# Trunk block: bidirectional gated recurrence, delta-rule heads, gated feed-forward, final norm

A Trainium2 kernel in Tile, and a series of changes to it. Each change is traced through the code, then its result is given.

The kernel normalises and transposes four 128-token chunks into `hh` and `hl`, then runs twelve recurrent blocks in `rg_group`, which leave their results in the `yr` tiles. Eight delta-rule heads follow in four groups of two: `dn_front` makes keys, queries and values, `dn_mats` the decayed triangular matrices `na`, `dn_inverse` their inverses, `dn_state` the chunk recurrence and `dn_out` the `ydn` tiles. `dn_inverse` inverts the 32-wide diagonal blocks on the vector engine after a round trip through DRAM, then joins them into 64-wide and 128-wide blocks with matmuls on `pr`, `px`, `pz`, `pr2` and `px2`. The gated recurrent branch `mixs` and the gates `gds` serve to combine both branches before the output projection, the feed-forward part and the final norm. Large working tiles come from the pool `t4`, PSUM banks from the tags `mm`, `ax` and `st`, and waits derived from the tracked reads and writes of each tile order the engines.

## The inputs

The reference program's inputs, by name, type and shape:

~~~text
x: float32 [1, 512, 1024]
mix_norm: float32 [1, 1024]
w_in: float32 [1, 1024, 9248]
rg_conv_w: float32 [1, 4, 1536]
rg_conv_b: float32 [1, 1536]
rg_wa: float32 [1, 2, 12, 128, 128]
rg_ba: float32 [1, 2, 1536]
rg_wx: float32 [1, 2, 12, 128, 128]
rg_bx: float32 [1, 2, 1536]
rg_lambda: float32 [1, 2, 1536]
w_rnn_proj: float32 [1, 1536, 1024]
dn_conv_w: float32 [1, 4, 3072]
dn_a_log: float32 [1, 2, 8]
dn_dt_bias: float32 [1, 2, 8]
dn_norm: float32 [1, 128]
w_dn_proj: float32 [1, 1024, 1024]
w_out: float32 [1, 1024, 1024]
ffn_norm: float32 [1, 1024]
w_gate_up: float32 [1, 1024, 5632]
w_down: float32 [1, 2816, 1024]
final_norm: float32 [1024]
~~~

## The kernel

This version passes the check below.

~~~python
from contextlib import ExitStack
import concourse.bass as bass
import concourse.tile as tile
from concourse import mybir
from concourse._compat import with_exitstack
F32 = mybir.dt.float32
F32R = mybir.dt.float32r
BF16 = mybir.dt.bfloat16
AF = mybir.ActivationFunctionType
ALU = mybir.AluOpType
PSUM = bass.MemoryType.PSUM
DRAM = bass.MemoryType.DRAM
P = 128
D = 1024
S = 512
NT = S // P
KD = D // P
D_RNN = 1536
NB = D_RNN // P
H = 8
DQK = H * P
C_RX, C_RY, C_Q, C_K, C_V, C_Z = 0, 1536, 3072, 4096, 5120, 6144
C_BA, C_G = 7168, 7200
D_FF = 2816
NF = D_FF // P
EPS = 1e-6
@with_exitstack
def trunk(ctx: ExitStack, tc: tile.TileContext, x, mix_norm, w_in, rg_conv_w, rg_conv_b, rg_wa, rg_ba, rg_wx, rg_bx,
          rg_lambda, w_rnn_proj, dn_conv_w, dn_a_log, dn_dt_bias, dn_norm, w_dn_proj, w_out, ffn_norm, w_gate_up,
          w_down, final_norm, out):
    nc = tc.nc
    V, A, G, T = nc.vector, nc.scalar, nc.gpsimd, nc.tensor
    DQ = nc.gpsimd
    cp = ctx.enter_context(tc.tile_pool(name="cp", bufs=1))
    wp = ctx.enter_context(tc.tile_pool(name="wp", bufs=2))
    t2 = ctx.enter_context(tc.tile_pool(name="t2", bufs=12))
    t4 = ctx.enter_context(tc.tile_pool(name="t4", bufs=20))
    dn = ctx.enter_context(tc.tile_pool(name="dn", bufs=1))
    hp = ctx.enter_context(tc.tile_pool(name="hp", bufs=1))
    sp = ctx.enter_context(tc.tile_pool(name="sp", bufs=2))
    dp = ctx.enter_context(tc.tile_pool(name="dp", bufs=2, space=DRAM))
    ps = ctx.enter_context(tc.tile_pool(name="ps", bufs=3, space=PSUM))
    uid = [0]
    def nm(s):
        uid[0] += 1
        return f"{s}{uid[0]}"
    def bank(tag, bufs):
        return ps.tile([P, 512], F32, tag=tag, name=nm(tag), bufs=bufs)
    def mmb():
        return bank("mm", 3)
    def axb():
        return bank("ax", 3)
    def stb():
        return bank("st", 2)
    def two(dt=F32, shape=(P, 512)):
        return t2.tile(list(shape), dt, tag="t2", name=nm("t2_"))
    def four(dt=F32, shape=(P, 2, 512)):
        return t4.tile(list(shape), dt, tag="t4", name=nm("t4_"))
    def small(shape, tag, bufs=2, dt=F32):
        return sp.tile(list(shape), dt, tag=tag, name=nm(tag), bufs=bufs)
    def const(shape, tag, dt=F32):
        return cp.tile(list(shape), dt, tag=tag, name=tag)
    last_table = [None]
    def act(out_, in_, func, **kw):
        if last_table[0] is None:
            i = A.activation(out_, in_, func, **kw)
        else:
            with tc.issue_after(last_table[0]):
                i = A.activation(out_, in_, func, **kw)
        last_table[0] = i.ins
        return i
    def f(ap):
        return ap.bitcast(F32)
    ident = const([P, P], "ident")
    identb = const([P, P], "identb", BF16)
    upi, loi, su, sl = (const([P, P], n) for n in ("upi", "loi", "su", "sl"))
    ones = const([P, P], "ones")
    slr, sur = const([P, P], "slr", F32R), const([P, P], "sur", F32R)
    nmf, nmb = const([P, P], "nmf", BF16), const([P, P], "nmb", BF16)
    eps_t = const([P, 1], "eps_t")
    G.memset(ones, 1.0)
    G.memset(eps_t, EPS)
    for t, pat, cm, op in ((upi, 1, -1, ALU.is_ge), (su, 1, -1, ALU.is_gt), (loi, -1, 1, ALU.is_ge), (sl, -1, 1, ALU.is_gt)):
        G.affine_select(out=t, in_=ones, pattern=[[pat, P]], compare_op=op, fill=0.0, base=0, channel_multiplier=cm)
    V.tensor_tensor(ident, upi, loi, ALU.mult)
    V.tensor_copy(identb, ident)
    V.tensor_copy(slr, sl)
    V.tensor_copy(sur, su)
    V.tensor_scalar(nmf, sl, -1000.0, None, ALU.mult)
    V.tensor_scalar(nmb, su, -1000.0, None, ALU.mult)
    def load_gain(src):
        g = cp.tile([P, D], F32, tag="gain", name=nm("gain"))
        A.dma_start(g, src.partition_broadcast(P))
        return g
    def rms_rstd(src, tag):
        ssq = small([P, 1], "ssq", 4)
        junk = four(shape=(P, D))
        A.activation(junk, src, AF.Square, accum_out=ssq)
        rst = small([P, 1], "rst", 4)
        act(rst, ssq, AF.Sqrt, scale=1.0 / D, bias=eps_t)
        rin = small([P, 1], "rin", 4)
        V.reciprocal(rin, rst)
        return rin
    xs = []
    for c in range(NT):
        xc = four(shape=(P, D))
        A.dma_start(xc, x[0, c * P:(c + 1) * P, :])
        xs.append(xc)
    gain = load_gain(mix_norm[0])
    def norm_transpose(src, gain_, hh, hl, c):
        rin = rms_rstd(src, f"n{c}")
        xn = four(shape=(P, D))
        V.scalar_tensor_tensor(xn, src, rin, gain_, ALU.mult, ALU.mult)
        for g2 in range(2):
            pt = axb()
            for j in range(4):
                kt = 4 * g2 + j
                T.transpose(pt[:, j * P:(j + 1) * P], xn[:, kt * P:(kt + 1) * P], ident)
            pv = pt.rearrange("p (k t) -> p k t", k=4)
            ho = hh[:, 4 * g2:4 * g2 + 4, c * P:(c + 1) * P]
            A.copy(ho, pv)
            V.tensor_tensor(hl[:, 4 * g2:4 * g2 + 4, c * P:(c + 1) * P], pv, f(ho), ALU.subtract)
    hh = hp.tile([P, KD, S], F32R, tag="hh", name="hh1")
    hl = hp.tile([P, KD, S], F32R, tag="hl", name="hl1")
    for c in range(NT):
        norm_transpose(xs[c], gain, hh, hl, c)
    prow = two(shape=(P, 2, P))
    G.memset(prow, 0.0)
    par = const([P, 2, P], "par")
    rows = [(rg_conv_w[0], "k (b p) -> (k b) p", 48), (rg_conv_b, "o (b p) -> (o b) p", 12),
            (rg_ba[0], "d (b p) -> (d b) p", 24), (rg_bx[0], "d (b p) -> (d b) p", 24), (dn_norm, "o (b p) -> (o b) p", 1)]
    r0 = 0
    off = []
    for src, pat, n in rows:
        G.dma_start(prow[r0:r0 + n, 0, :], src.rearrange(pat, p=P))
        off.append(r0)
        r0 += n
    G.dma_start(prow[0:96, 1, :], dn_conv_w[0].rearrange("k (b p) -> (k b) p", p=P))
    G.dma_start(prow[96:120, 1, :], rg_lambda[0].rearrange("d (b p) -> (d b) p", p=P))
    ppar = axb()
    for i in range(2):
        T.transpose(ppar[:, i * P:(i + 1) * P], prow[:, i, :], ident)
    V.tensor_copy(par.rearrange("p a b -> p (a b)"), ppar[:, 0:2 * P])
    O_CW, O_CB, O_BA, O_BX, O_DN = off
    def pcol(i, j):
        return par[:, i, j:j + 1]
    rg_w = lambda k, b: pcol(0, O_CW + 12 * k + b)
    rg_b = lambda b: pcol(0, O_CB + b)
    dn_w = lambda k, b: pcol(1, 24 * k + b)
    zero_t = const([P, 1], "zero_t")
    G.memset(zero_t, 0.0)
    def softplus(dst, src, shape, tag):
        ab = small(shape, tag + "a", 1)
        A.activation(ab, src, AF.Abs)
        e = small(shape, tag + "e", 1)
        act(e, ab, AF.Exp, scale=-1.0)
        w = small(shape, tag + "w", 1)
        V.tensor_scalar(w, e, 1.0, None, ALU.add)
        ln = small(shape, tag + "l", 1)
        act(ln, w, AF.Ln)
        wm = small(shape, tag + "m", 1)
        V.tensor_scalar(wm, w, -1.0, None, ALU.add)
        V.tensor_tensor(wm, e, wm, ALU.subtract)
        V.reciprocal(w, w)
        V.tensor_tensor(wm, wm, w, ALU.mult)
        V.tensor_tensor(ln, ln, wm, ALU.add)
        V.scalar_tensor_tensor(dst, src, 0.0, ln, ALU.max, ALU.add)
    win = w_in[0].rearrange("(k p) n -> p k n", p=P)
    def weights(src, kk, m=P):
        raw = wp.tile([P, 8, P], F32, tag="wraw", name=nm("wraw"), bufs=3)
        hi = wp.tile([P, 8, P], F32R, tag="whi", name=nm("whi"))
        lo = wp.tile([P, 8, P], F32R, tag="wlo", name=nm("wlo"))
        nc.sync.dma_start(raw[:, :kk, :m], src)
        A.copy(hi[:, :kk, :m], raw[:, :kk, :m])
        V.tensor_tensor(lo[:, :kk, :m], raw[:, :kk, :m], f(hi[:, :kk, :m]), ALU.subtract)
        return hi, lo
    def mm3(po, hi, lo, xh, xl, kk, first, last, m=P):
        for k in range(kk):
            T.matmul(po, hi[:, k, :m], xh(k), start=first and k == 0, stop=False)
            T.matmul(po, hi[:, k, :m], xl(k), start=False, stop=False)
        for k in range(kk):
            T.matmul(po, lo[:, k, :m], xh(k), start=False, stop=last and k == kk - 1)
    def in_proj(col, m=P):
        hi, lo = weights(win[:, :, col:col + m], KD, m)
        po = mmb()
        mm3(po[:m, :], hi, lo, lambda k: hh[:, k, :], lambda k: hl[:, k, :], KD, True, True, m)
        return po
    def split(src, pair):
        A.copy(pair[:, 0, :], src)
        V.tensor_tensor(pair[:, 1, :], src, f(pair[:, 0, :]), ALU.subtract)
    def conv(po, w, bias):
        u = two()
        A.activation(u, po, AF.Identity, scale=w(2), bias=bias)
        V.scalar_tensor_tensor(u[:, 2:S], po[:, 0:S - 2], w(0), u[:, 2:S], ALU.mult, ALU.add)
        V.scalar_tensor_tensor(u[:, 1:S], po[:, 0:S - 1], w(1), u[:, 1:S], ALU.mult, ALU.add)
        V.scalar_tensor_tensor(u[:, 0:S - 1], po[:, 1:S], w(3), u[:, 0:S - 1], ALU.mult, ALU.add)
        return u
    dtb = const([P, 16], "dtb")
    alog = const([P, 16], "alog")
    G.dma_start(dtb, dn_dt_bias[0].rearrange("d h -> (d h)").partition_broadcast(P))
    G.dma_start(alog, dn_a_log[0].rearrange("d h -> (d h)").partition_broadcast(P))
    pba = in_proj(C_BA, 32)
    bas = const([32, S], "bas")
    A.copy(bas, pba[:32, :])
    pbt = axb()
    for c in range(NT):
        T.transpose(pbt[:, c * 32:(c + 1) * 32], bas[:, c * P:(c + 1) * P], ident[:32, :32])
    bav = pbt[:, 0:128].rearrange("p (c g) -> p g c", c=NT)
    tg = const([P, 16, NT], "tg")
    V.tensor_tensor(tg, bav[:, 16:32, :], dtb.unsqueeze(2).to_broadcast([P, 16, NT]), ALU.add)
    beta = const([P, 64], "beta")
    bsb = const([P, 16, NT], "bsb")
    V.tensor_copy(bsb, bav[:, 0:16, :])
    act(beta, bsb.rearrange("p a c -> p (a c)"), AF.Sigmoid)
    tgf = tg.rearrange("p a c -> p (a c)")
    lam = const([P, 24], "lam")
    V.tensor_scalar(lam, par[:, 1, 96:120], -1.0, None, ALU.mult)
    spt = const([P, 88], "spt")
    cat = const([P, 88], "cat")
    V.tensor_copy(cat[:, 0:64], tgf)
    V.tensor_copy(cat[:, 64:88], lam)
    softplus(spt, cat, [P, 88], "sp")
    ea = const([P, 16], "ea")
    act(ea, alog, AF.Exp)
    gt = const([P, 64], "gt")
    V.scalar_tensor_tensor(gt.rearrange("p (a c) -> p a c", c=NT), spt[:, 0:64].rearrange("p (a c) -> p a c", c=NT), -1.0,
                           ea.unsqueeze(2).to_broadcast([P, 16, NT]), ALU.mult, ALU.mult)
    rgs = const([P, 24], "rgs")
    V.tensor_scalar(rgs, spt[:, 64:88], -8.0, None, ALU.mult)
    rgt = const([P, 24], "rgt")
    V.tensor_scalar(rgt, rgs, -0.5, None, ALU.mult)
    gh, gl = const([P, 64], "gh", F32R), const([P, 64], "gl", F32R)
    V.tensor_copy(gh, gt)
    V.tensor_tensor(gl, gt, f(gh), ALU.subtract)
    pg = axb()
    for d, (m1, m2) in enumerate(((upi, sl), (loi, su))):
        T.matmul(pg[:, 32 * d:32 * d + 32], m1, gt[:, 32 * d:32 * d + 32], start=True, stop=True)
        T.matmul(pg[:, 64 + 32 * d:96 + 32 * d], m2, gt[:, 32 * d:32 * d + 32], start=True, stop=True)
    T.matmul(pg[:, 128:192], ones, gt, start=True, stop=True)
    ge = const([P, 3, 64], "ge")
    act(ge.rearrange("p a b -> p (a b)"), pg[:, 0:192], AF.Exp)
    egc, elast, egl = ge[:, 0, :], ge[:, 1, :], ge[:, 2, :]
    negc = const([P, 64], "negc")
    V.tensor_scalar(negc, egc, -1.0, None, ALU.mult)
    wa = rg_wa[0].rearrange("d n k j -> k n d j")
    wx = rg_wx[0].rearrange("d n k j -> k n d j")
    yr = [None] * NB
    def rg_front(b):
        raw = wp.tile([P, 4, P], F32, tag="graw", name=nm("graw"), bufs=1)
        nc.sync.dma_start(raw[:, 0:2, :], wa[:, b])
        nc.sync.dma_start(raw[:, 2:4, :], wx[:, b])
        ghi = wp.tile([P, 4, P], F32R, tag="ghi", name=nm("ghi"), bufs=1)
        glo = wp.tile([P, 4, P], F32R, tag="glo", name=nm("glo"), bufs=1)
        A.copy(ghi, raw)
        V.tensor_tensor(glo, raw, f(ghi), ALU.subtract)
        po = in_proj(C_RX + b * P)
        u = conv(po, lambda k: rg_w(k, b), rg_b(b))
        us = four(F32R)
        split(u, us)
        r, i = four(), four()
        for q in range(4):
            d = q % 2
            pq = axb()
            T.matmul(pq, ghi[:, q, :], us[:, 0, :], start=True, stop=False)
            T.matmul(pq, ghi[:, q, :], us[:, 1, :], start=False, stop=False)
            T.matmul(pq, glo[:, q, :], us[:, 0, :], start=False, stop=True)
            dst = (r if q < 2 else i)[:, d, :]
            act(dst, pq, AF.Sigmoid, bias=pcol(0, (O_BA if q < 2 else O_BX) + 12 * d + b))
        V.tensor_tensor(i, i, u.unsqueeze(1).to_broadcast([P, 2, S]), ALU.mult)
        return r, i
    def rg_exp(b, r):
        a, th = four(), four()
        for d in range(2):
            act(a[:, d, :], r[:, d, :], AF.Exp, scale=rgs[:, 12 * d + b:12 * d + b + 1])
        for d in range(2):
            act(th[:, d, :], r[:, d, :], AF.Tanh, scale=rgt[:, 12 * d + b:12 * d + b + 1])
        return a, th
    def rg_rest(b, iu, a, th):
        act(th, th, AF.Sqrt)
        V.scalar_tensor_tensor(th, a, 1.0, th, ALU.add, ALU.mult)
        V.tensor_tensor(th, th, iu, ALU.mult)
        hs = four()
        V.tensor_tensor_scan(hs[:, 0, :], a[:, 0, :], th[:, 0, :], 0.0, ALU.mult, ALU.add)
        V.tensor_tensor_scan(hs[:, 1, ::-1], a[:, 1, ::-1], th[:, 1, ::-1], 0.0, ALU.mult, ALU.add)
        V.tensor_tensor(hs[:, 0, :], hs[:, 0, :], hs[:, 1, :], ALU.add)
        return hs
    def rg_out(b, hs):
        po = in_proj(C_RY + b * P)
        gy = two()
        act(gy, po, AF.Gelu_apprx_tanh)
        V.tensor_tensor(gy, hs[:, 0, :], gy, ALU.mult)
        y = four(F32R)
        split(gy, y)
        yr[b] = y
    def rg_group(bs):
        fr = [rg_front(b) for b in bs]
        ex = [rg_exp(b, r) for b, (r, i) in zip(bs, fr)]
        hs = [rg_rest(b, i, a, th) for b, (r, i), (a, th) in zip(bs, fr, ex)]
        for b, h_ in zip(bs, hs):
            rg_out(b, h_)
    mix = [None] * KD
    def gate_tile(col):
        po = in_proj(col)
        g = two()
        act(g, po, AF.Sigmoid)
        return g
    def k_proj(wv, n, kts, acts):
        po = mmb()
        done = 0
        while done < kts:
            kk = min(8 if kts == 8 else 6, kts - done)
            hi, lo = weights(wv[:, done:done + kk, n * P:(n + 1) * P], kk)
            mm3(po, hi, lo, lambda k: acts[done + k][:, 0, :], lambda k: acts[done + k][:, 1, :], kk, done == 0, done + kk == kts)
            done += kk
        return po
    kq = {}
    ktok, vn, osum, ydn = {}, {}, {}, [None] * H
    rn, n2, nq = {}, {}, {}
    def dn_front(g):
        hs_ = (2 * g, 2 * g + 1)
        pre = {}
        for h in hs_:
            for j, c0 in enumerate((C_K, C_Q, C_V)):
                po = in_proj(c0 + h * P)
                blk = (8, 0, 16)[j] + h
                pre[h, j] = conv(po, lambda k: dn_w(k, blk), zero_t)
        vT = {}
        for h in hs_:
            kq[h] = four()
            act(kq[h][:, 0, :], pre[h, 0], AF.Silu)
            act(kq[h][:, 1, :], pre[h, 1], AF.Silu)
            vT[h] = pre[h, 2]
            act(vT[h], pre[h, 2], AF.Silu)
        ssq = small([P, 2, 2, NT], "dssq", 2)
        pv_ = {}
        for hi_, h in enumerate(hs_):
            for j in range(2):
                pt = axb()
                for c in range(NT):
                    T.transpose(pt[:, c * P:(c + 1) * P], kq[h][:, j, c * P:(c + 1) * P], ident)
                junk = two()
                for c in range(NT):
                    A.activation(junk[:, c * P:(c + 1) * P], pt[:, c * P:(c + 1) * P], AF.Square, accum_out=ssq[:, j, hi_, c:c + 1])
                if j == 0:
                    ktok[h] = two()
                    A.copy(ktok[h], pt)
        rt = small([P, 2, 2, NT], "drt", 2)
        act(rt, ssq, AF.Sqrt, bias=eps_t)
        nn = small([P, 8], "n2", 2)
        V.tensor_scalar(nn, ssq[:, 0].rearrange("p h c -> p (h c)"), EPS, None, ALU.add)
        V.reciprocal(nn, nn)
        nq_ = small([P, 2, NT], "nq", 3)
        V.reciprocal(nq_, rt[:, 1])
        V.tensor_scalar(nq_, nq_, float(P) ** -0.5, None, ALU.mult)
        n2[g], nq[g] = nn, nq_
        for hi_, h in enumerate(hs_):
            pt = axb()
            for c in range(NT):
                T.transpose(pt[:, c * P:(c + 1) * P], vT[h][:, c * P:(c + 1) * P], ident)
            vn[h] = two()
            V.tensor_tensor(vn[h].rearrange("p (c d) -> p c d", c=NT), pt.rearrange("p (c d) -> p c d", c=NT),
                            rt[:, 0, hi_, :].unsqueeze(2).to_broadcast([P, NT, P]), ALU.mult)
    sg, kd, na, yinv = {}, {}, {}, {}
    def dn_mats(g):
        hs_ = (2 * g, 2 * g + 1)
        s_ = small([P, 2, 8], "dns", 2)
        bv = beta.rearrange("p (d x) -> p d x", d=2)[:, :, 8 * g:8 * g + 8]
        V.tensor_tensor(s_, bv, n2[g].unsqueeze(1).to_broadcast([P, 2, 8]), ALU.mult)
        sE = small([P, 2, 8], "dnse", 2)
        V.tensor_tensor(sE, s_, elast.rearrange("p (d x) -> p d x", d=2)[:, :, 8 * g:8 * g + 8], ALU.mult)
        sg[g] = s_
        dts = {}
        for d in range(2):
            for h in hs_:
                c0 = 32 * d + 4 * h
                rh, rl = two(F32R), two(F32R)
                mk = (upi if d == 0 else loi).unsqueeze(1).to_broadcast([P, NT, P])
                for r_, g_ in ((rh, gh), (rl, gl)):
                    V.tensor_tensor(r_.rearrange("p (c i) -> p c i", c=NT), mk, f(g_[:, c0:c0 + 4]).unsqueeze(2).to_broadcast([P, NT, P]), ALU.mult)
                pd = axb()
                lt = slr if d == 0 else sur
                T.matmul(pd, lt, rh, start=True, stop=False)
                T.matmul(pd, lt, rl, start=False, stop=False)
                T.matmul(pd.rearrange("p (c i) -> p c i", c=NT), identb, (nmf if d == 0 else nmb).unsqueeze(1).to_broadcast([P, NT, P]),
                         start=False, stop=True)
                dt_ = two()
                act(dt_, pd, AF.Exp)
                dts[d, h] = dt_
        na[g] = dn.tile([P, 2, 2, 8, P], F32, tag="na", name=nm("na"))
        for hi_, h in enumerate(hs_):
            for cc in range(2):
                pk = axb()
                for c2 in range(2):
                    c = 2 * cc + c2
                    T.matmul(pk[:, c2 * 256:(c2 + 1) * 256].rearrange("p (a i) -> p a i", a=2), kq[h][:, 0, c * P:(c + 1) * P],
                             kq[h][:, :, c * P:(c + 1) * P], start=True, stop=True)
                for c2 in range(2):
                    c = 2 * cc + c2
                    for d in range(2):
                        V.scalar_tensor_tensor(na[g][:, :, d, 4 * hi_ + c, :], pk[:, c2 * 256:(c2 + 1) * 256].rearrange("p (a i) -> p a i", a=2),
                                               s_[:, d, 4 * hi_ + c:4 * hi_ + c + 1],
                                               dts[d, h][:, c * P:(c + 1) * P].unsqueeze(1).to_broadcast([P, 2, P]), ALU.mult, ALU.mult)
        for hi_, h in enumerate(hs_):
            kd[h] = four(shape=(P, 2, NT, P))
            for d in range(2):
                for c in range(NT):
                    G.tensor_scalar(kd[h][:, d, c, :], ktok[h][:, c * P:(c + 1) * P], sE[:, d, 4 * hi_ + c:4 * hi_ + c + 1], 1.0, ALU.mult, ALU.mult)
    def dn_inverse(g):
        hs_ = (2 * g, 2 * g + 1)
        sn = dp.tile([4, 2, 8, 32, 32], F32, tag="sn", name=nm("sn"))
        Y = [na[g][:, 0, d] for d in range(2)]
        for b in range(4):
            DQ.dma_start(sn[b].rearrange("d p r c -> r d p c"), na[g][32 * b:32 * b + 32, 0, :, :, 32 * b:32 * b + 32])
        B = four(shape=(P, 32, 32))
        B2 = four(shape=(P, 32, 32))
        for b in range(4):
            DQ.dma_start(B[8 * b:8 * b + 8], sn[b, 0])
            DQ.dma_start(B2[32 + 8 * b:40 + 8 * b], sn[b, 1])
        V.tensor_copy(B[32:64], B2[32:64].rearrange("p r c -> p c r"))
        X = four(shape=(P, 32, 32))
        V.tensor_scalar(X[0:64], B[0:64], -1.0, None, ALU.mult)
        tmp = two(shape=(P, 256))
        for l in range(30, 0, -1):
            n = 31 - l
            tv = tmp[0:64, 0:l * n].rearrange("p (j c) -> p j c", j=l)
            V.tensor_tensor(tv, B[0:64, 0:l, l:l + 1].to_broadcast([64, l, n]), X[0:64, l, l + 1:32].unsqueeze(1).to_broadcast([64, l, n]), ALU.mult)
            V.tensor_tensor(X[0:64, 0:l, l + 1:32], X[0:64, 0:l, l + 1:32], tv, ALU.subtract)
        V.memset(X.rearrange("p r c -> p (r c)")[0:64, 0:1024:33], 1.0)
        XT = B2
        V.tensor_copy(XT[0:64], X[0:64].rearrange("p r c -> p c r"))
        sy = dp.tile([2, 4, 2, 8, 32, 32], F32, tag="sy", name=nm("sy"))
        for d in range(2):
            for z in range(2):
                src = X if z == d else XT
                for b in range(4):
                    DQ.dma_start(sy[z, b, d], src[32 * d + 8 * b:32 * d + 8 * b + 8])
        Z = four(shape=(P, 2, 8, 64))
        G.memset(Z, 0.0)
        for b in range(4):
            DQ.dma_start(na[g][32 * b:32 * b + 32, 0, :, :, 32 * b:32 * b + 32], sy[0, b].rearrange("d p r c -> r d p c"))
            o = 32 * (b % 2)
            DQ.dma_start(Z[32 * b:32 * b + 32, :, :, o:o + 32], sy[1, b].rearrange("d p r c -> r d p c"))
        pr = axb()
        for hi_, h in enumerate(hs_):
            for c in range(NT):
                p8 = 4 * hi_ + c
                for b0 in (0, 2):
                    b1 = b0 + 1
                    for d, (i0, i1) in enumerate(((b0, b1), (b1, b0))):
                        T.matmul(pr[32 * i1:32 * i1 + 32, 32 * p8:32 * p8 + 32], Y[d][32 * i0:32 * i0 + 32, p8, 32 * i1:32 * i1 + 32],
                                 Z[32 * i0:32 * i0 + 32, d, p8, 32 * (i0 % 2):32 * (i0 % 2) + 32], start=True, stop=True,
                                 tile_position=(32 * i0, 32 * i1))
        R = two(shape=(P, 512))
        A.activation(R[:, 0:256], pr[:, 0:256], AF.Copy, scale=-1.0)
        px, pz = axb(), axb()
        for p8 in range(8):
            for b0 in (0, 2):
                b1 = b0 + 1
                for d, (i0, i1) in enumerate(((b0, b1), (b1, b0))):
                    rr = R[32 * i1:32 * i1 + 32, 32 * p8:32 * p8 + 32]
                    yy = Y[d][32 * i1:32 * i1 + 32, p8, 32 * i1:32 * i1 + 32]
                    T.matmul(px[32 * i0:32 * i0 + 32, 32 * p8:32 * p8 + 32], rr, yy, start=True, stop=True, tile_position=(32 * i1, 32 * i0))
                    T.matmul(pz[32 * i1:32 * i1 + 32, 32 * p8:32 * p8 + 32], yy, rr, start=True, stop=True, tile_position=(32 * i1, 32 * i1))
        for b0 in (0, 2):
            b1 = b0 + 1
            for d, (i0, i1) in enumerate(((b0, b1), (b1, b0))):
                A.copy(Y[d][32 * i0:32 * i0 + 32, :, 32 * i1:32 * i1 + 32], px[32 * i0:32 * i0 + 32, 0:256].rearrange("p (a c) -> p a c", c=32))
                o = 32 * (i0 % 2)
                A.copy(Z[32 * i1:32 * i1 + 32, d, :, o:o + 32], pz[32 * i1:32 * i1 + 32, 0:256].rearrange("p (a c) -> p a c", c=32))
        pr2 = axb()
        for hi_, h in enumerate(hs_):
            for c in range(NT):
                p8 = 4 * hi_ + c
                for d, (i0, i1) in enumerate(((0, 64), (64, 0))):
                    T.matmul(pr2[i1:i1 + 64, 64 * p8:64 * p8 + 64], Y[d][i0:i0 + 64, p8, i1:i1 + 64], Z[i0:i0 + 64, d, p8, :],
                             start=True, stop=True, tile_position=(i0, i1))
        R2 = two(shape=(P, 512))
        A.activation(R2, pr2, AF.Copy, scale=-1.0)
        px2 = axb()
        for p8 in range(8):
            for d, (i0, i1) in enumerate(((0, 64), (64, 0))):
                T.matmul(px2[i0:i0 + 64, 64 * p8:64 * p8 + 64], R2[i1:i1 + 64, 64 * p8:64 * p8 + 64], Y[d][i1:i1 + 64, p8, i1:i1 + 64],
                         start=True, stop=True, tile_position=(i1, i0))
        for d, (i0, i1) in enumerate(((0, 64), (64, 0))):
            A.copy(Y[d][i0:i0 + 64, :, i1:i1 + 64], px2[i0:i0 + 64, :].rearrange("p (a c) -> p a c", c=64))
        yinv[g] = Y
    def dn_state(g):
        hs_ = (2 * g, 2 * g + 1)
        Y = yinv[g]
        chains = [(d, hi_) for d in range(2) for hi_ in range(2)]
        st = two()
        seen = {}
        for hi_, h in enumerate(hs_):
            osum[h] = two()
        for step in range(NT):
            cs = {ch: (step if ch[0] == 0 else NT - 1 - step) for ch in chains}
            sl4 = {ch: slice(i * P, (i + 1) * P) for i, ch in enumerate(chains)}
            if step:
                pks = stb()
                for ch in chains:
                    c = cs[ch]
                    T.matmul(pks[:, sl4[ch]], kq[hs_[ch[1]]][:, 0, c * P:(c + 1) * P], st[:, sl4[ch]], start=True, stop=True)
                rhs = two()
                for ch in chains:
                    d, hi_ = ch
                    c, h = cs[ch], hs_[hi_]
                    col = 32 * d + 4 * h + c
                    V.scalar_tensor_tensor(rhs[:, sl4[ch]], pks[:, sl4[ch]], negc[:, col:col + 1], vn[h][:, c * P:(c + 1) * P], ALU.mult, ALU.add)
            py = stb()
            for ch in chains:
                d, hi_ = ch
                c = cs[ch]
                r_ = rhs[:, sl4[ch]] if step else vn[hs_[hi_]][:, c * P:(c + 1) * P]
                T.matmul(py[:, sl4[ch]], Y[d][:, 4 * hi_ + c, :], r_, start=True, stop=True)
            ys = two()
            A.copy(ys, py)
            if step < NT - 1:
                pu = stb()
                for ch in chains:
                    d, hi_ = ch
                    T.matmul(pu[:, sl4[ch]], kd[hs_[hi_]][:, d, cs[ch], :], ys[:, sl4[ch]], start=True, stop=True)
                if step == 0:
                    nst = two()
                    A.copy(nst, pu)
                else:
                    nst = two()
                    for ch in chains:
                        d, hi_ = ch
                        col = 32 * d + 4 * hs_[hi_] + cs[ch]
                        V.scalar_tensor_tensor(nst[:, sl4[ch]], st[:, sl4[ch]], egl[:, col:col + 1], pu[:, sl4[ch]], ALU.mult, ALU.add)
            if step:
                pq = axb()
                for ch in chains:
                    c = cs[ch]
                    T.matmul(pq[:, sl4[ch]], kq[hs_[ch[1]]][:, 1, c * P:(c + 1) * P], st[:, sl4[ch]], start=True, stop=True)
            pi = axb()
            for ch in chains:
                d, hi_ = ch
                T.matmul(pi[:, sl4[ch]], na[g][:, 1, d, 4 * hi_ + cs[ch], :], ys[:, sl4[ch]], start=True, stop=True)
            for ch in chains:
                d, hi_ = ch
                h, c = hs_[hi_], cs[ch]
                col = 32 * d + 4 * h + c
                o = osum[h][:, c * P:(c + 1) * P]
                first = (h, c) not in seen
                seen[h, c] = 1
                if not first:
                    V.tensor_tensor(o, o, pi[:, sl4[ch]], ALU.add)
                    add = o
                else:
                    add = None
                if step:
                    if first:
                        A.copy(o, pi[:, sl4[ch]])
                    V.scalar_tensor_tensor(o, pq[:, sl4[ch]], egc[:, col:col + 1], o, ALU.mult, ALU.add)
                elif first:
                    A.copy(o, pi[:, sl4[ch]])
            if step < NT - 1:
                st = nst
    def dn_out(g):
        hs_ = (2 * g, 2 * g + 1)
        szs = {}
        for h in hs_:
            po = in_proj(C_Z + h * P)
            szs[h] = two()
            act(szs[h], po, AF.Silu)
        so = small([P, 2, NT], "so", 2)
        for hi_, h in enumerate(hs_):
            junk = two()
            for c in range(NT):
                A.activation(junk[:, c * P:(c + 1) * P], osum[h][:, c * P:(c + 1) * P], AF.Square, accum_out=so[:, hi_, c:c + 1])
        V.tensor_tensor(so, so, nq[g], ALU.mult)
        V.tensor_tensor(so, so, nq[g], ALU.mult)
        act(so, so, AF.Sqrt, scale=1.0 / P, bias=eps_t)
        V.reciprocal(so, so)
        V.tensor_tensor(so, so, nq[g], ALU.mult)
        for hi_, h in enumerate(hs_):
            ov = osum[h].rearrange("p (c d) -> p c d", c=NT)
            V.tensor_tensor(ov, ov, so[:, hi_, :].unsqueeze(2).to_broadcast([P, NT, P]), ALU.mult)
            pt = axb()
            for c in range(NT):
                T.transpose(pt[:, c * P:(c + 1) * P], osum[h][:, c * P:(c + 1) * P], ident)
            V.scalar_tensor_tensor(szs[h], pt, pcol(0, O_DN), szs[h], ALU.mult, ALU.mult)
            ydn[h] = four(F32R)
            split(szs[h], ydn[h])
    for t in range(4):
        rg_group([3 * t, 3 * t + 1, 3 * t + 2])
    wr = w_rnn_proj[0].rearrange("(k p) n -> p k n", p=P)
    wd = w_dn_proj[0].rearrange("(k p) n -> p k n", p=P)
    mixs = [four() for _ in range(4)]
    gds = [four() for _ in range(4)]
    def rnn_side(n):
        po = in_proj(C_G + n * P)
        g = two()
        act(g, po, AF.Sigmoid)
        po2 = k_proj(wr, n, NB, yr)
        V.tensor_tensor(mixs[n // 2][:, n % 2, :], po2, g, ALU.mult)
    def dn_gate(n):
        po = in_proj(C_G + D + n * P)
        act(gds[n // 2][:, n % 2, :], po, AF.Sigmoid)
    dn_front(0)
    for g in range(4):
        dn_mats(g)
        dn_inverse(g)
        dn_state(g)
        dn_out(g)
        if g < 3:
            dn_front(g + 1)
        if g == 0:
            for n in range(KD):
                rnn_side(n)
        else:
            for n in range(3 * g - 3, min(3 * g, KD)):
                dn_gate(n)
    mh = []
    for n in range(KD):
        po = k_proj(wd, n, KD, ydn)
        m_ = mixs[n // 2][:, n % 2, :]
        t_ = two()
        V.tensor_tensor(t_, po, gds[n // 2][:, n % 2, :], ALU.mult)
        V.tensor_tensor(t_, t_, m_, ALU.add)
        y = four(F32R)
        split(t_, y)
        mh.append(y)
    x1 = []
    for c in range(NT):
        xc = four(shape=(P, D))
        A.dma_start(xc, x[0, c * P:(c + 1) * P, :])
        x1.append(xc)
    gain2 = load_gain(ffn_norm[0])
    def weights_w(src):
        raw = wp.tile([P, 2, 512], F32, tag="wraw", name=nm("wraw"), bufs=3)
        nc.sync.dma_start(raw, src)
        hi = four(F32R)
        lo = four(F32R)
        A.copy(hi, raw)
        V.tensor_tensor(lo, raw, f(hi), ALU.subtract)
        return hi, lo
    wo = w_out[0].rearrange("(k p) n -> p k n", p=P)
    hh2 = hp.tile([P, KD, S], F32R, tag="hh", name="hh2")
    hl2 = hp.tile([P, KD, S], F32R, tag="hl", name="hl2")
    for half in range(2):
        ws = [weights_w(wo[:, 2 * k2:2 * k2 + 2, half * 512:(half + 1) * 512]) for k2 in range(4)]
        for c in range(NT):
            po = mmb()
            cs_ = slice(c * P, (c + 1) * P)
            for k in range(KD):
                hi, lo = ws[k // 2]
                T.matmul(po, mh[k][:, 0, cs_], hi[:, k % 2, :], start=k == 0, stop=False)
                T.matmul(po, mh[k][:, 0, cs_], lo[:, k % 2, :], start=False, stop=False)
                T.matmul(po, mh[k][:, 1, cs_], hi[:, k % 2, :], start=False, stop=k == KD - 1)
            xv = x1[c][:, half * 512:(half + 1) * 512]
            V.tensor_tensor(xv, po, xv, ALU.add)
            if half:
                norm_transpose(x1[c], gain2, hh2, hl2, c)
    wg = w_gate_up[0].rearrange("(k p) n -> p k n", p=P)
    fa = []
    for n in range(NF):
        pos = []
        for c0 in (n * P, D_FF + n * P):
            hi, lo = weights(wg[:, :, c0:c0 + P], KD)
            po = mmb()
            mm3(po, hi, lo, lambda k: hh2[:, k, :], lambda k: hl2[:, k, :], KD, True, True)
            pos.append(po)
        s_ = two()
        act(s_, pos[0], AF.Silu)
        V.tensor_tensor(s_, s_, pos[1], ALU.mult)
        y = four(F32R)
        split(s_, y)
        fa.append(y)
    gain3 = load_gain(final_norm)
    wdn = w_down[0].rearrange("(k p) n -> p k n", p=P)
    banks = [[(mmb, mmb, mmb, axb, axb, axb, stb, stb)[2 * c + hf]() for hf in range(2)] for c in range(NT)]
    for k in range(NF):
        raw = wp.tile([P, 1024], F32, tag="wraw", name=nm("wraw"), bufs=3)
        nc.sync.dma_start(raw, wdn[:, k, :])
        hi = wp.tile([P, 1024], F32R, tag="whi", name=nm("whi"))
        lo = wp.tile([P, 1024], F32R, tag="wlo", name=nm("wlo"))
        A.copy(hi, raw)
        V.tensor_tensor(lo, raw, f(hi), ALU.subtract)
        for c in range(NT):
            cs_ = slice(c * P, (c + 1) * P)
            for hf in range(2):
                hs_ = slice(hf * 512, (hf + 1) * 512)
                T.matmul(banks[c][hf], fa[k][:, 0, cs_], hi[:, hs_], start=k == 0, stop=False)
                T.matmul(banks[c][hf], fa[k][:, 0, cs_], lo[:, hs_], start=False, stop=False)
                T.matmul(banks[c][hf], fa[k][:, 1, cs_], hi[:, hs_], start=False, stop=k == NF - 1)
    for c in range(NT):
        for hf in range(2):
            xv = x1[c][:, hf * 512:(hf + 1) * 512]
            V.tensor_tensor(xv, banks[c][hf], xv, ALU.add)
        rin = rms_rstd(x1[c], f"f{c}")
        V.scalar_tensor_tensor(x1[c], x1[c], rin, gain3, ALU.mult, ALU.mult)
        nc.sync.dma_start(out[0, c * P:(c + 1) * P, :], x1[c])
_INS = ["x", "mix_norm", "w_in", "rg_conv_w", "rg_conv_b", "rg_wa", "rg_ba", "rg_wx", "rg_bx", "rg_lambda", "w_rnn_proj",
        "dn_conv_w", "dn_a_log", "dn_dt_bias", "dn_norm", "w_dn_proj", "w_out", "ffn_norm", "w_gate_up", "w_down", "final_norm"]
_OUTS = [((1, 512, 1024), "float32")]
def kernel(**inputs):
    import numpy as _np
    import concourse.bacc as _bacc
    import concourse.tile as _tile
    from concourse import mybir as _mybir
    from concourse.bass_utils import run_bass_kernel_spmd as _run
    nc = _bacc.Bacc("TRN2", target_bir_lowering=False, num_devices=1)
    arrays, args = {}, []
    for name in _INS:
        a = _np.ascontiguousarray(inputs[name])
        arrays[f"in_{name}_dram"] = a
        args.append(nc.dram_tensor(f"in_{name}_dram", a.shape, _mybir.dt.from_np(a.dtype), kind="ExternalInput").ap())
    for i, (shape, dtype) in enumerate(_OUTS):
        dt = _mybir.dt.from_np(_np.dtype(dtype))
        args.append(nc.dram_tensor(f"out_{i}_dram", shape, dt, kind="ExternalOutput").ap())
    with _tile.TileContext(nc) as tc:
        trunk(tc, *args)
    r = _run(nc, [arrays], core_ids=[0])
    got = tuple(r.results[0][f"out_{i}_dram"] for i in range(len(_OUTS)))
    return got[0]
~~~

## The check

Each version is built for the chip and then run in the instruction-level simulator with its race detector on. The run must end, and the outputs must be finite and agree with the reference within bounds. A version can fail by a data race (a PSUM bank conflict among them), a semaphore race, a deadlock, NaN or inf, wrong values, a read of memory that it has not written, or a refusal by the build. The simulator fills memory that was never written with NaN and refuses most reads of bytes that still belong to an earlier tile. Tile gives a tile its slot at its first write; tiles of one tag take their slots in the order in which the code first writes them, while other ready work may be reordered; a deadlock over slots is found when the kernel is built.

## Change 1, to the kernel above

~~~diff
--- before.py
+++ after.py
@@ -428,18 +428,20 @@
         V.memset(X.rearrange("p r c -> p (r c)")[0:64, 0:1024:33], 1.0)
         XT = B2
         V.tensor_copy(XT[0:64], X[0:64].rearrange("p r c -> p c r"))
-        sy = dp.tile([2, 4, 2, 8, 32, 32], F32, tag="sy", name=nm("sy"))
+        sy = dp.tile([2, 2, 4, 8, 32, 32], F32, tag="sy", name=nm("sy"))
         for d in range(2):
             for z in range(2):
                 src = X if z == d else XT
-                for b in range(4):
-                    DQ.dma_start(sy[z, b, d], src[32 * d + 8 * b:32 * d + 8 * b + 8])
+                G.dma_start(sy[z, d].rearrange("b p r c -> (b p) r c"), src[32 * d:32 * d + 32])
+        Y = [four(shape=(P, 8, P)) for _ in range(2)]
         Z = four(shape=(P, 2, 8, 64))
         G.memset(Z, 0.0)
-        for b in range(4):
-            DQ.dma_start(na[g][32 * b:32 * b + 32, 0, :, :, 32 * b:32 * b + 32], sy[0, b].rearrange("d p r c -> r d p c"))
-            o = 32 * (b % 2)
-            DQ.dma_start(Z[32 * b:32 * b + 32, :, :, o:o + 32], sy[1, b].rearrange("d p r c -> r d p c"))
+        for d in range(2):
+            G.memset(Y[d], 0.0)
+            for b in range(4):
+                G.dma_start(Y[d][32 * b:32 * b + 32, :, 32 * b:32 * b + 32], sy[0, d, b].rearrange("p r c -> r p c"))
+                o = 32 * (b % 2)
+                G.dma_start(Z[32 * b:32 * b + 32, d, :, o:o + 32], sy[1, d, b].rearrange("p r c -> r p c"))
         pr = axb()
         for hi_, h in enumerate(hs_):
             for c in range(NT):
~~~

The change regroups the sy layout and its DMAs, and makes Y two separate zeroed t4 tiles that receive the inverted diagonal blocks formerly written back into na[g]. Two things are to be checked: whether every block of Y that the pr and pr2 matmuls read holds the value they need, and whether t4's 20 slots cover the two added tiles while yr is still live.

`Y = [four(shape=(P, 8, P)) for _ in range(2)]` rebinds `Y`, until then a view of `na[g]`. The new tiles are written by `G.memset(Y[d], 0.0)` and by DMAs into `Y[d][32 * b:32 * b + 32, :, 32 * b:32 * b + 32]`, the diagonal blocks. The `pr` matmuls read rows 32·i0 and columns 32·i1 with `i0` and `i1` different; for `d` = 0 that begins with rows 0:32, columns 32:64. The coupling values for that block stand in `na[g]`, and no line copies them. `pr` therefore reads 0, and `R`, `px` and `pz` are 0. `pr2` reads the off-diagonal 64-wide block of `Y`, also 0, so `px2` is 0.

Group 0 holds 12 `yr`, 2 `kq`, 2 `kd`, `B`, `B2`, `X` and `Z`: 20 tiles. The two `Y` memsets take slots that `B`, `B2` and `X` give back after the substitution and the `sy` DMAs, none of which waits on `Y`. The slots suffice.

`yinv[g]` is thus only four inverted diagonal blocks. `dn_state` multiplies by it, and tokens in different 32-blocks lose their coupling: the output values are wrong.

Verdict: it gives wrong values.

Result: the version gave wrong values.

~~~text
output 0 (1, 512, 1024): relative error 7.389e-02 (under 2e-2 is asked for); farthest at (0, 240, 100): 2.426766872406006 for 12.016742706298828
~~~

## Change 2, to the kernel above

~~~diff
--- before.py
+++ after.py
@@ -598,20 +598,16 @@
     def dn_gate(n):
         po = in_proj(C_G + D + n * P)
         act(gds[n // 2][:, n % 2, :], po, AF.Sigmoid)
-    dn_front(0)
+    for n in range(KD):
+        rnn_side(n)
     for g in range(4):
+        dn_front(g)
         dn_mats(g)
         dn_inverse(g)
         dn_state(g)
         dn_out(g)
-        if g < 3:
-            dn_front(g + 1)
-        if g == 0:
-            for n in range(KD):
-                rnn_side(n)
-        else:
-            for n in range(3 * g - 3, min(3 * g, KD)):
-                dn_gate(n)
+    for n in range(KD):
+        dn_gate(n)
     mh = []
     for n in range(KD):
         po = k_proj(wd, n, KD, ydn)
~~~

The change runs every rnn_side call before the group loop, calls dn_front(g) at the top of each group, and runs every dn_gate call after the loop. Two things are to be checked: whether the t4 tiles live at each point of the new order fit 20 slots with releases that can be reached, and whether each group's kq, ktok, vn, n2 and nq are written before dn_mats, dn_state and dn_out read them.

After the four `rg_group` calls 12 `yr` tiles are live, and the eight `rnn_side` calls first write the 4 `mixs` tiles: 16. Their `k_proj` matmuls are the last readers of `yr` and wait on no later `t4` tile, so the 12 slots come back. Group g then holds 4 `mixs`, 2g `ydn`, 2 `kq`, 2 `kd`, `B`, `B2`, `X` and `Z`, which is 12 + 2g and at most 18 of 20. After the loop 4 `mixs`, 8 `ydn` and 4 `gds` make 16. In the `mh` loop every second `n` frees one `mixs` and one `gds` before its `y` is written, so the count stays at 17 or below.

`dn_front(g)` writes `kq`, `ktok`, `vn`, `n2[g]` and `nq[g]` for heads 2g and 2g + 1. It stands directly above `dn_mats(g)`, which reads `kq`, `ktok` and `n2[g]`; `dn_state(g)` reads `kq` and `vn`, and `dn_out(g)` reads `nq[g]`. Each read follows its write in the code, so the tracked dependency makes it wait. All `gds` halves, `n` 0 to 7, are written before `mh` reads them.

Verdict: it passes the check.

Result: the version passed the check.

## Change 3, on top of change 2

~~~diff
--- before.py
+++ after.py
@@ -30,12 +30,10 @@
           w_down, final_norm, out):
     nc = tc.nc
     V, A, G, T = nc.vector, nc.scalar, nc.gpsimd, nc.tensor
-    DQ = nc.gpsimd
     cp = ctx.enter_context(tc.tile_pool(name="cp", bufs=1))
     wp = ctx.enter_context(tc.tile_pool(name="wp", bufs=2))
     t2 = ctx.enter_context(tc.tile_pool(name="t2", bufs=12))
-    t4 = ctx.enter_context(tc.tile_pool(name="t4", bufs=20))
-    dn = ctx.enter_context(tc.tile_pool(name="dn", bufs=1))
+    t4 = ctx.enter_context(tc.tile_pool(name="t4", bufs=24))
     hp = ctx.enter_context(tc.tile_pool(name="hp", bufs=1))
     sp = ctx.enter_context(tc.tile_pool(name="sp", bufs=2))
     dp = ctx.enter_context(tc.tile_pool(name="dp", bufs=2, space=DRAM))
@@ -208,6 +206,7 @@
     bav = pbt[:, 0:128].rearrange("p (c g) -> p g c", c=NT)
     tg = const([P, 16, NT], "tg")
     V.tensor_tensor(tg, bav[:, 16:32, :], dtb.unsqueeze(2).to_broadcast([P, 16, NT]), ALU.add)
+    eb = const([P, 16, NT], "eb")
     beta = const([P, 64], "beta")
     bsb = const([P, 16, NT], "bsb")
     V.tensor_copy(bsb, bav[:, 0:16, :])
@@ -298,6 +297,7 @@
         hs = [rg_rest(b, i, a, th) for b, (r, i), (a, th) in zip(bs, fr, ex)]
         for b, h_ in zip(bs, hs):
             rg_out(b, h_)
+    mixr = four(shape=(P, 2, 512))
     mix = [None] * KD
     def gate_tile(col):
         po = in_proj(col)
@@ -386,8 +386,9 @@
                 dt_ = two()
                 act(dt_, pd, AF.Exp)
                 dts[d, h] = dt_
-        na[g] = dn.tile([P, 2, 2, 8, P], F32, tag="na", name=nm("na"))
-        for hi_, h in enumerate(hs_):
+        for hi_, h in enumerate(hs_):
+            for d in range(2):
+                na[d, h] = four(shape=(P, 2, NT, P))
             for cc in range(2):
                 pk = axb()
                 for c2 in range(2):
@@ -397,7 +398,7 @@
                 for c2 in range(2):
                     c = 2 * cc + c2
                     for d in range(2):
-                        V.scalar_tensor_tensor(na[g][:, :, d, 4 * hi_ + c, :], pk[:, c2 * 256:(c2 + 1) * 256].rearrange("p (a i) -> p a i", a=2),
+                        V.scalar_tensor_tensor(na[d, h][:, :, c, :], pk[:, c2 * 256:(c2 + 1) * 256].rearrange("p (a i) -> p a i", a=2),
                                                s_[:, d, 4 * hi_ + c:4 * hi_ + c + 1],
                                                dts[d, h][:, c * P:(c + 1) * P].unsqueeze(1).to_broadcast([P, 2, P]), ALU.mult, ALU.mult)
         for hi_, h in enumerate(hs_):
@@ -407,15 +408,15 @@
                     G.tensor_scalar(kd[h][:, d, c, :], ktok[h][:, c * P:(c + 1) * P], sE[:, d, 4 * hi_ + c:4 * hi_ + c + 1], 1.0, ALU.mult, ALU.mult)
     def dn_inverse(g):
         hs_ = (2 * g, 2 * g + 1)
-        sn = dp.tile([4, 2, 8, 32, 32], F32, tag="sn", name=nm("sn"))
-        Y = [na[g][:, 0, d] for d in range(2)]
-        for b in range(4):
-            DQ.dma_start(sn[b].rearrange("d p r c -> r d p c"), na[g][32 * b:32 * b + 32, 0, :, :, 32 * b:32 * b + 32])
+        sn = dp.tile([2, 4, 8, 32, 32], F32, tag="sn", name=nm("sn"))
+        for d in range(2):
+            for hi_, h in enumerate(hs_):
+                for b in range(4):
+                    G.dma_start(sn[d, b, 4 * hi_:4 * hi_ + 4].rearrange("p r c -> r p c"), na[d, h][32 * b:32 * b + 32, 0, :, 32 * b:32 * b + 32])
         B = four(shape=(P, 32, 32))
         B2 = four(shape=(P, 32, 32))
-        for b in range(4):
-            DQ.dma_start(B[8 * b:8 * b + 8], sn[b, 0])
-            DQ.dma_start(B2[32 + 8 * b:40 + 8 * b], sn[b, 1])
+        G.dma_start(B[0:32], sn[0].rearrange("b p r c -> (b p) r c"))
+        G.dma_start(B2[32:64], sn[1].rearrange("b p r c -> (b p) r c"))
         V.tensor_copy(B[32:64], B2[32:64].rearrange("p r c -> p c r"))
         X = four(shape=(P, 32, 32))
         V.tensor_scalar(X[0:64], B[0:64], -1.0, None, ALU.mult)
@@ -428,18 +429,20 @@
         V.memset(X.rearrange("p r c -> p (r c)")[0:64, 0:1024:33], 1.0)
         XT = B2
         V.tensor_copy(XT[0:64], X[0:64].rearrange("p r c -> p c r"))
-        sy = dp.tile([2, 4, 2, 8, 32, 32], F32, tag="sy", name=nm("sy"))
+        sy = dp.tile([2, 2, 4, 8, 32, 32], F32, tag="sy", name=nm("sy"))
         for d in range(2):
             for z in range(2):
                 src = X if z == d else XT
-                for b in range(4):
-                    DQ.dma_start(sy[z, b, d], src[32 * d + 8 * b:32 * d + 8 * b + 8])
+                G.dma_start(sy[z, d].rearrange("b p r c -> (b p) r c"), src[32 * d:32 * d + 32])
+        Y = [four(shape=(P, 8, P)) for _ in range(2)]
         Z = four(shape=(P, 2, 8, 64))
         G.memset(Z, 0.0)
-        for b in range(4):
-            DQ.dma_start(na[g][32 * b:32 * b + 32, 0, :, :, 32 * b:32 * b + 32], sy[0, b].rearrange("d p r c -> r d p c"))
-            o = 32 * (b % 2)
-            DQ.dma_start(Z[32 * b:32 * b + 32, :, :, o:o + 32], sy[1, b].rearrange("d p r c -> r d p c"))
+        for d in range(2):
+            G.memset(Y[d], 0.0)
+            for b in range(4):
+                G.dma_start(Y[d][32 * b:32 * b + 32, :, 32 * b:32 * b + 32], sy[0, d, b].rearrange("p r c -> r p c"))
+                o = 32 * (b % 2)
+                G.dma_start(Z[32 * b:32 * b + 32, d, :, o:o + 32], sy[1, d, b].rearrange("p r c -> r p c"))
         pr = axb()
         for hi_, h in enumerate(hs_):
             for c in range(NT):
@@ -472,7 +475,7 @@
             for c in range(NT):
                 p8 = 4 * hi_ + c
                 for d, (i0, i1) in enumerate(((0, 64), (64, 0))):
-                    T.matmul(pr2[i1:i1 + 64, 64 * p8:64 * p8 + 64], Y[d][i0:i0 + 64, p8, i1:i1 + 64], Z[i0:i0 + 64, d, p8, :],
+                    T.matmul(pr2[i1:i1 + 64, 64 * p8:64 * p8 + 64], na[d, h][i0:i0 + 64, 0, c, i1:i1 + 64], Z[i0:i0 + 64, d, p8, :],
                              start=True, stop=True, tile_position=(i0, i1))
         R2 = two(shape=(P, 512))
         A.activation(R2, pr2, AF.Copy, scale=-1.0)
@@ -536,7 +539,7 @@
             pi = axb()
             for ch in chains:
                 d, hi_ = ch
-                T.matmul(pi[:, sl4[ch]], na[g][:, 1, d, 4 * hi_ + cs[ch], :], ys[:, sl4[ch]], start=True, stop=True)
+                T.matmul(pi[:, sl4[ch]], na[d, hs_[hi_]][:, 1, cs[ch], :], ys[:, sl4[ch]], start=True, stop=True)
             for ch in chains:
                 d, hi_ = ch
                 h, c = hs_[hi_], cs[ch]
~~~

The change splits na into per-direction, per-head t4 tiles, builds the inverse in new zeroed Y tiles, points pr2 and pi at na, raises t4 to 24, and declares eb and mixr. Two things are to be checked: whether the t4 tiles live in dn_inverse fit 24 slots, and whether the off-diagonal blocks that the pr matmuls take from Y[d] are the coupling blocks of the matrix being inverted.

At group 3 the live `t4` tiles are 4 `mixs`, 6 `ydn`, 2 `kq`, 4 `na` and 2 `kd`, which make 18. `B`, `B2` and `X` bring 21, and `Z` and the two `Y` tiles 24, even if none of these six is released. That equals `bufs=24`. `eb` and `mixr` are never written, so neither takes a slot. The slots hold.

Each `Y[d]` is written by `G.memset(Y[d], 0.0)` and by four DMAs into its diagonal blocks. The `pr` matmul still takes `Y[d][32 * i0:32 * i0 + 32, p8, 32 * i1:32 * i1 + 32]` with `i0` and `i1` different: for `d` = 0, rows 0:32 and columns 32:64 come first. The coupling values stand in `na[d, h]`; `Y` holds 0 there. So `pr`, `R`, `px` and `pz` are 0, and the copies put 0 into `Y` and `Z`.

`pr2` reads the true 64-wide coupling from `na`, but multiplies it by 64-wide blocks inverted as if their two halves were independent. `yinv[g]` is wrong in all four groups, and so are the output values.

Verdict: it gives wrong values.

Result: the version gave wrong values.

~~~text
output 0 (1, 512, 1024): relative error 6.109e-02 (under 2e-2 is asked for); farthest at (0, 240, 100): 2.2350432872772217 for 12.016742706298828
~~~

## Change 4, on top of change 2

~~~diff
--- before.py
+++ after.py
@@ -30,12 +30,10 @@
           w_down, final_norm, out):
     nc = tc.nc
     V, A, G, T = nc.vector, nc.scalar, nc.gpsimd, nc.tensor
-    DQ = nc.gpsimd
     cp = ctx.enter_context(tc.tile_pool(name="cp", bufs=1))
     wp = ctx.enter_context(tc.tile_pool(name="wp", bufs=2))
     t2 = ctx.enter_context(tc.tile_pool(name="t2", bufs=12))
-    t4 = ctx.enter_context(tc.tile_pool(name="t4", bufs=20))
-    dn = ctx.enter_context(tc.tile_pool(name="dn", bufs=1))
+    t4 = ctx.enter_context(tc.tile_pool(name="t4", bufs=24))
     hp = ctx.enter_context(tc.tile_pool(name="hp", bufs=1))
     sp = ctx.enter_context(tc.tile_pool(name="sp", bufs=2))
     dp = ctx.enter_context(tc.tile_pool(name="dp", bufs=2, space=DRAM))
@@ -208,6 +206,7 @@
     bav = pbt[:, 0:128].rearrange("p (c g) -> p g c", c=NT)
     tg = const([P, 16, NT], "tg")
     V.tensor_tensor(tg, bav[:, 16:32, :], dtb.unsqueeze(2).to_broadcast([P, 16, NT]), ALU.add)
+    eb = const([P, 16, NT], "eb")
     beta = const([P, 64], "beta")
     bsb = const([P, 16, NT], "bsb")
     V.tensor_copy(bsb, bav[:, 0:16, :])
@@ -386,8 +385,9 @@
                 dt_ = two()
                 act(dt_, pd, AF.Exp)
                 dts[d, h] = dt_
-        na[g] = dn.tile([P, 2, 2, 8, P], F32, tag="na", name=nm("na"))
-        for hi_, h in enumerate(hs_):
+        for hi_, h in enumerate(hs_):
+            for d in range(2):
+                na[d, h] = four(shape=(P, 2, NT, P))
             for cc in range(2):
                 pk = axb()
                 for c2 in range(2):
@@ -397,7 +397,7 @@
                 for c2 in range(2):
                     c = 2 * cc + c2
                     for d in range(2):
-                        V.scalar_tensor_tensor(na[g][:, :, d, 4 * hi_ + c, :], pk[:, c2 * 256:(c2 + 1) * 256].rearrange("p (a i) -> p a i", a=2),
+                        V.scalar_tensor_tensor(na[d, h][:, :, c, :], pk[:, c2 * 256:(c2 + 1) * 256].rearrange("p (a i) -> p a i", a=2),
                                                s_[:, d, 4 * hi_ + c:4 * hi_ + c + 1],
                                                dts[d, h][:, c * P:(c + 1) * P].unsqueeze(1).to_broadcast([P, 2, P]), ALU.mult, ALU.mult)
         for hi_, h in enumerate(hs_):
@@ -407,15 +407,15 @@
                     G.tensor_scalar(kd[h][:, d, c, :], ktok[h][:, c * P:(c + 1) * P], sE[:, d, 4 * hi_ + c:4 * hi_ + c + 1], 1.0, ALU.mult, ALU.mult)
     def dn_inverse(g):
         hs_ = (2 * g, 2 * g + 1)
-        sn = dp.tile([4, 2, 8, 32, 32], F32, tag="sn", name=nm("sn"))
-        Y = [na[g][:, 0, d] for d in range(2)]
-        for b in range(4):
-            DQ.dma_start(sn[b].rearrange("d p r c -> r d p c"), na[g][32 * b:32 * b + 32, 0, :, :, 32 * b:32 * b + 32])
+        sn = dp.tile([2, 4, 8, 32, 32], F32, tag="sn", name=nm("sn"))
+        for d in range(2):
+            for hi_, h in enumerate(hs_):
+                for b in range(4):
+                    G.dma_start(sn[d, b, 4 * hi_:4 * hi_ + 4].rearrange("p r c -> r p c"), na[d, h][32 * b:32 * b + 32, 0, :, 32 * b:32 * b + 32])
         B = four(shape=(P, 32, 32))
         B2 = four(shape=(P, 32, 32))
-        for b in range(4):
-            DQ.dma_start(B[8 * b:8 * b + 8], sn[b, 0])
-            DQ.dma_start(B2[32 + 8 * b:40 + 8 * b], sn[b, 1])
+        G.dma_start(B[0:32], sn[0].rearrange("b p r c -> (b p) r c"))
+        G.dma_start(B2[32:64], sn[1].rearrange("b p r c -> (b p) r c"))
         V.tensor_copy(B[32:64], B2[32:64].rearrange("p r c -> p c r"))
         X = four(shape=(P, 32, 32))
         V.tensor_scalar(X[0:64], B[0:64], -1.0, None, ALU.mult)
@@ -428,18 +428,20 @@
         V.memset(X.rearrange("p r c -> p (r c)")[0:64, 0:1024:33], 1.0)
         XT = B2
         V.tensor_copy(XT[0:64], X[0:64].rearrange("p r c -> p c r"))
-        sy = dp.tile([2, 4, 2, 8, 32, 32], F32, tag="sy", name=nm("sy"))
+        sy = dp.tile([2, 2, 4, 8, 32, 32], F32, tag="sy", name=nm("sy"))
         for d in range(2):
             for z in range(2):
                 src = X if z == d else XT
-                for b in range(4):
-                    DQ.dma_start(sy[z, b, d], src[32 * d + 8 * b:32 * d + 8 * b + 8])
+                G.dma_start(sy[z, d].rearrange("b p r c -> (b p) r c"), src[32 * d:32 * d + 32])
+        Y = [four(shape=(P, 8, P)) for _ in range(2)]
         Z = four(shape=(P, 2, 8, 64))
         G.memset(Z, 0.0)
-        for b in range(4):
-            DQ.dma_start(na[g][32 * b:32 * b + 32, 0, :, :, 32 * b:32 * b + 32], sy[0, b].rearrange("d p r c -> r d p c"))
-            o = 32 * (b % 2)
-            DQ.dma_start(Z[32 * b:32 * b + 32, :, :, o:o + 32], sy[1, b].rearrange("d p r c -> r d p c"))
+        for d in range(2):
+            G.memset(Y[d], 0.0)
+            for b in range(4):
+                G.dma_start(Y[d][32 * b:32 * b + 32, :, 32 * b:32 * b + 32], sy[0, d, b].rearrange("p r c -> r p c"))
+                o = 32 * (b % 2)
+                G.dma_start(Z[32 * b:32 * b + 32, d, :, o:o + 32], sy[1, d, b].rearrange("p r c -> r p c"))
         pr = axb()
         for hi_, h in enumerate(hs_):
             for c in range(NT):
@@ -447,7 +449,7 @@
                 for b0 in (0, 2):
                     b1 = b0 + 1
                     for d, (i0, i1) in enumerate(((b0, b1), (b1, b0))):
-                        T.matmul(pr[32 * i1:32 * i1 + 32, 32 * p8:32 * p8 + 32], Y[d][32 * i0:32 * i0 + 32, p8, 32 * i1:32 * i1 + 32],
+                        T.matmul(pr[32 * i1:32 * i1 + 32, 32 * p8:32 * p8 + 32], na[d, h][32 * i0:32 * i0 + 32, 0, c, 32 * i1:32 * i1 + 32],
                                  Z[32 * i0:32 * i0 + 32, d, p8, 32 * (i0 % 2):32 * (i0 % 2) + 32], start=True, stop=True,
                                  tile_position=(32 * i0, 32 * i1))
         R = two(shape=(P, 512))
@@ -472,7 +474,7 @@
             for c in range(NT):
                 p8 = 4 * hi_ + c
                 for d, (i0, i1) in enumerate(((0, 64), (64, 0))):
-                    T.matmul(pr2[i1:i1 + 64, 64 * p8:64 * p8 + 64], Y[d][i0:i0 + 64, p8, i1:i1 + 64], Z[i0:i0 + 64, d, p8, :],
+                    T.matmul(pr2[i1:i1 + 64, 64 * p8:64 * p8 + 64], na[d, h][i0:i0 + 64, 0, c, i1:i1 + 64], Z[i0:i0 + 64, d, p8, :],
                              start=True, stop=True, tile_position=(i0, i1))
         R2 = two(shape=(P, 512))
         A.activation(R2, pr2, AF.Copy, scale=-1.0)
@@ -536,7 +538,7 @@
             pi = axb()
             for ch in chains:
                 d, hi_ = ch
-                T.matmul(pi[:, sl4[ch]], na[g][:, 1, d, 4 * hi_ + cs[ch], :], ys[:, sl4[ch]], start=True, stop=True)
+                T.matmul(pi[:, sl4[ch]], na[d, hs_[hi_]][:, 1, cs[ch], :], ys[:, sl4[ch]], start=True, stop=True)
             for ch in chains:
                 d, hi_ = ch
                 h, c = hs_[hi_], cs[ch]
~~~

The change splits na into per-direction, per-head t4 tiles, builds the inverse in new zeroed Y tiles, points pr, pr2 and pi at na, raises t4 to 24, and declares eb. Two things are to be checked: whether pr, px, pr2 and px2 each take the right block from na or Y, and whether the t4 tiles live in dn_inverse fit 24 slots.

`pr` takes from `na[d, h]` the block at rows 32·i0, columns 32·i1; call it C. The `sy` DMAs put the inverse E of diagonal block i1 into `Y`, and the transpose of A, the inverse of block i0, into `Z`. The Trainium skill's page "TensorE: Matmul & The Clock Gate" gives a matmul as `lhsT.T @ rhs`. So `pr` is (AC)ᵀ, `R` its negative, `px` −ACE and `pz` the transpose of that: the off-diagonal block of the inverse, copied to `Y`, and its transpose, copied to `Z`. `pr2` repeats this with the 64-wide coupling from `na`, and `px2` with the joined diagonal block of `Y`, whose remaining quarter is the memset's 0. After `dn_mats` nothing writes `na`, so every C is intact, and `pi` reads its index 1.

Group 3 holds 4 `mixs`, 6 `ydn`, 2 `kq`, 4 `na` and 2 `kd`: 18. `B`, `B2`, `X`, `Z` and two `Y` make 24, the pool's size, without a single release. Earlier groups have fewer `ydn`, and the `rnn_side` calls, which free `yr`, need of these tiles the 4 `mixs` alone, 16 with `yr`. The four added slots of 4 KiB per partition replace the 16 KiB `na` of the deleted pool `dn`. `eb`, never written, takes no slot.

Verdict: it passes the check.

Result: the version passed the check.

## Change 5, on top of change 4

~~~diff
--- before.py
+++ after.py
@@ -297,6 +297,7 @@
         hs = [rg_rest(b, i, a, th) for b, (r, i), (a, th) in zip(bs, fr, ex)]
         for b, h_ in zip(bs, hs):
             rg_out(b, h_)
+    mixr = four(shape=(P, 2, 512))
     mix = [None] * KD
     def gate_tile(col):
         po = in_proj(col)
@@ -468,7 +469,7 @@
             for d, (i0, i1) in enumerate(((b0, b1), (b1, b0))):
                 A.copy(Y[d][32 * i0:32 * i0 + 32, :, 32 * i1:32 * i1 + 32], px[32 * i0:32 * i0 + 32, 0:256].rearrange("p (a c) -> p a c", c=32))
                 o = 32 * (i0 % 2)
-                A.copy(Z[32 * i1:32 * i1 + 32, d, :, o:o + 32], pz[32 * i1:32 * i1 + 32, 0:256].rearrange("p (a c) -> p a c", c=32))
+                A.copy(Z[32 * i1:32 * i1 + 32, d, :, o:o + 32], px[32 * i1:32 * i1 + 32, 256:512].rearrange("p (a c) -> p a c", c=32))
         pr2 = axb()
         for hi_, h in enumerate(hs_):
             for c in range(NT):
~~~

The change takes the source of the second block copy into Z from columns 256:512 of px instead of columns 0:256 of pz, and declares an unused mixr. Two things are to be checked: whether pz, still written by its matmuls, gives its ax slot back in time for later tiles, and whether columns 256:512 of px hold the products that Z needs when the copy reads them.

`pr`, `px` and `pz` occupy the three `ax` banks. `pz` now has 32 writers, 8 values of `p8` times two `b0` times two `d`, and no reader. Its release hangs on those matmuls alone, and they need only `R` and `Y`. `pr` is released once the activation into `R` has read it, so `pr2` and `px2` get their banks. `mixr` is never written and holds nothing.

The `px` matmuls write `px[32 * i0:32 * i0 + 32, 32 * p8:32 * p8 + 32]`. With `p8` from 0 to 7 this covers columns 0:256 in the four quadrants, and no line writes columns 256:512. In the first pass, `b0` = 0 and `d` = 0, the copy into `Y` reads written columns. The next copy reads `px[32 * i1:32 * i1 + 32, 256:512]` with `i1` = 1, bytes that `px` never wrote and that still belong to an earlier `ax` tile. The read is refused there, in group 0.

On a chip it is a fault too: the Trainium skill's page "PSUM — Partial Sum Buffer" states that bytes a matmul does not write keep their old data, so `Z` would receive stale values.

Verdict: it reads memory that it has not written, or goes out of bounds.

Result: the version read memory that it had not written, or went out of bounds.

~~~text
RuntimeError: Attempt to read data for psum tensor ax529_2949 (id: 122) accessed memory that's potentially conflicting with
  - ax514_2768 (line 46, id: 119)
~~~
